# A change to a kernel

A Trainium2 kernel in raw Bass. Each change is traced through the code before it is run; then its result is given, and at the end why.

## The inputs

From the reference program:

~~~python
D_MODEL = 1024
BATCH = 1
SEQ = 512
DEPTH = 2
CHUNK = 64
RMS_EPS = 1e-6
DN_WIDTH = D_MODEL // 2
DN_DHEAD = 128
DN_HEADS = DN_WIDTH // DN_DHEAD
DN_CONV = 4
SA_WIDTH = D_MODEL // 4
SA_DHEAD = 64
SA_HEADS = SA_WIDTH // SA_DHEAD
SA_DKV = SA_DHEAD
IDX_HEADS = 4
IDX_DHEAD = 64
IDX_TOPK_MAX = 256
Q_BLOCK = 128
HG_WIDTH = D_MODEL // 4
HG_DHEAD = 64
HG_HEADS = HG_WIDTH // HG_DHEAD
D_MIX = DN_WIDTH + SA_WIDTH + HG_WIDTH
D_FF = 2816
FFN_CONV = 3
SPLIT_SIZES = (DN_WIDTH, DN_WIDTH, DN_WIDTH, DN_WIDTH, DN_HEADS, DN_HEADS,
               SA_WIDTH, SA_DKV, SA_DKV, IDX_HEADS * IDX_DHEAD, IDX_DHEAD, IDX_HEADS,
               HG_WIDTH, HG_WIDTH, HG_WIDTH, HG_WIDTH)
D_IN = sum(SPLIT_SIZES)
SPLIT_POINTS = tuple(int(p) for p in np.cumsum(SPLIT_SIZES)[:-1])
HEAD_DIM = 64
LRU_WIDTH = D_MODEL // 2
LRU_BLOCKS = LRU_WIDTH // HEAD_DIM
SB_HEADS = D_MODEL // 256
FOX_HEADS = D_MODEL // 256
SB_WIDTH = SB_HEADS * HEAD_DIM
CONV_WIDTH = 4
LRU_C = 8.0
def setup_inputs(seed=0):
    out = dict(first_inputs(seed))
    for name, value in second_inputs(seed + 1).items():
        if name != "x":
            out[name + "_2"] = value
    return out
def setup_inputs(seed=0):
    import zlib
    import numpy as np
    out = dict(_drawn_inputs(seed))
    spreads = {}
    factors = {'hg_lb': 7.337,
     'hg_norm': 2.996,
     'b_fgate_2': 34.216,
     'conv_b_2': 2.889,
     'b_rgate_2': 57.214,
     'b_igate_2': 32.888,
     'g_qk_2': 3.513}
    for name, (base, spread) in spreads.items():
        noise = np.random.default_rng([zlib.crc32(name.encode()), seed]).standard_normal(out[name].shape)
        drawn = base * np.exp(spread * noise) if base else spread * noise
        out[name] = __import__('jax').numpy.asarray(drawn.astype(out[name].dtype))
    for name, factor in factors.items():
        out[name] = (out[name] * factor).astype(out[name].dtype)
    return out
~~~

## The kernel

This version passes the check below. Parts that the changes do not touch are left out, as marked.

~~~python
from contextlib import ExitStack, contextmanager
import concourse.bass as bass
from concourse import mybir
F32 = mybir.dt.float32
F32R = mybir.dt.float32r
I32 = mybir.dt.int32
ALU = mybir.AluOpType
ACT = mybir.ActivationFunctionType
AX = mybir.AxisListType.X
P = 128
T = 512
NT = T // P
# ... lines 13 to 15 left out
C = 64
NC = T // C
# ... lines 18 to 33 left out
HGQ, HGF, HGI, HGG = 2764, 3020, 3276, 3532
# ... lines 35 to 49 left out
HEADS = range(4)
# ... lines 51 to 74 left out
B_TAP, B_DNC, B_DNN, B_HGN, B_LB = 0, 2 * NF, 2 * NF + 48, 2 * NF + 49, 2 * NF + 50
# ... lines 76 to 79 left out
        self.sem = ctx.enter_context(nc.semaphore(name))
# ... lines 81 to 84 left out
    def next(self, eng, n=1):
        at = self.seen.setdefault(id(eng), [0, 0])
        at[1] += n
        eng.wait_ge(self.sem, at[0] + at[1])
# ... lines 89 to 114 left out
def program(nc, a, out):
    ctx = ExitStack()
    with ctx:
        def sb(name, *shape, dt=F32):
            return ctx.enter_context(nc.sbuf_tensor(name, list(shape), dt))
        def ev(name):
            return Event(nc, ctx, name)
        ps = ctx.enter_context(nc.psum_tensor("ps", [P, 8, 512], F32))
# ... lines 123 to 128 left out
        std = sb("std", P, T)
        rstd = sb("rstd", P, T)
        ident = sb("ident", P, P)
# ... lines 132 to 143 left out
        epsc = sb("epsc", P, 1)
# ... lines 145 to 187 left out
        dnT = take(12, T)
        zT = take(4, T)
# ... lines 190 to 195 left out
        hgq = take(2, T)
        hgf = take(2, T)
        hgg = take(2, T)
        hgi = take(NT, 256)
        ol = [rounded("ol1", at[0], 8, T)]
        oT = take(8, T)
        at_bet = at[0]
        bet = take(T)
# ... lines 204 to 227 left out
        gtmp = saqi[:, 0, :]
# ... lines 229 to 238 left out
        qe = [take(T // 2) for m in range(2)]
# ... lines 240 to 243 left out
        hqd, hkd, kdT = wide(kb, 0), wide(kb, 1), wide(kd, 0)
        hgl = sav[:, 0, 0:2 * NC].rearrange("p (q c) -> p q c", q=2)
        hS = arena[:, at_bet:at_bet + 2 * T].rearrange("p (c q d) -> p c q d", c=NC, q=2)
        ho = dnT[:, 9:11, :]
        yT = dnT[:, 0:8, :]
        hk = [saq[:, q, :] for q in range(2)]
        hb = [saqi[:, q, :] for q in range(2)]
        hs = [hgf[:, q, :] for q in range(2)]
        he = [sak, saki]
# ... lines 253 to 267 stand in the diff
        sbq = take(2, T)
        sbk = take(4, T)
# ... lines 270 to 272 left out
        ol.append(rounded("ol2", at[0], 8, T))
# ... lines 274 to 325 left out
        dve_order = ev("dve_order")
        act_order = ev("act_order")
# ... lines 328 to 330 left out
        mm_free = ev("mm_free")
        bc_done = ev("bc_done")
        bc_used = ev("bc_used")
        sq_ready = ev("sq_ready")
        sq_used = ev("sq_used")
        std_done = ev("std_done")
        rec_done = ev("rec_done")
# ... lines 338 to 355 left out
        ix_used = ev("ix_used")
# ... lines 357 to 364 left out
        g_in = ev("g_in")
        g_abs = ev("g_abs")
        g_soft = ev("g_soft")
# ... lines 368 to 383 left out
        hg_eb = ev("hg_eb")
        hg_qd = ev("hg_qd")
        hg_b = ev("hg_b")
        hg_sub = ev("hg_sub")
        hg_exp = ev("hg_exp")
        hg_qk = ev("hg_qk")
        hg_gram = ev("hg_gram")
# ... lines 391 to 396 stand in the diff
        hg_kd = ev("hg_kd")
        hg_turn = ev("hg_turn")
        hg_turned = ev("hg_turned")
        hg_ds = ev("hg_ds")
        hg_s = ev("hg_s")
        hg_o = ev("hg_o")
        hg_oc = ev("hg_oc")
        mix_ready = ev("mix_ready")
        o_set = ev("o_set")
        o_hi = ev("o_hi")
        o_lo = ev("o_lo")
# ... lines 408 to 438 left out
        small2_copied = ev("small2_copied")
        small_loaded = ev("small_loaded")
        in_mixers = [bc_done, bc_used, ix_go, s_raw, s_turn, small_hi, small_lo, small_done, v_raw, v_turn, v_copied,
# ... lines 442 to 448 stand in the diff
                     pad_ready, small2_copied]
        x_in = a["x"]
# ... lines 451 to 464 left out
        def _(sp):
# ... lines 466 to 468 left out
            def slot(halves, i=None):
# ... lines 470 to 475 left out
                for dst, src in halves(p):
                    sp.dma_start(dst, src).then_inc(w_loaded[p].sem, 16)
# ... lines 478 to 508 left out
            def rows(dst, src, part):
                sp.dma_start(dst, src).then_inc(p_loaded[part].sem, 16)
# ... lines 511 to 541 left out
            for l in range(DEPTH):
# ... lines 543 to 552 left out
                    for o in range(DEPTH):
                        rows_2(o, 2)
                slot(lambda p: [(wring[:, p, 0, :, :], w[:, :, SAK:SAK + P])])
# ... lines 556 to 562 stand in the diff
                    slot(cols(wo, c, c + P))
                ffn(at_layer(up1, l), dn1[bass.ds(l, 1)].rearrange("l f d -> (l f) d"))
            for l in range(DEPTH):
# ... lines 566 to 584 left out
        def _(g):
# ... lines 586 to 641 left out
            for l in range(DEPTH):
                for n in range(POOL_SPLITS):
                    p, h = (11 + n // 2) % 2, n % 2
                    if n == POOL_SPLITS - 2:
# ... lines 646 to 650 left out
                        for m in range(BY_POOL, HG_ITEMS):
                            L = LEVELS[m // 2]
# ... lines 653 to 702 left out
        def _(s):
            link = Order(s, act_order)
            n_sq = [0]
            n_norm = [0]
# ... lines 707 to 714 left out
            def split(i=None, whole=False, first=None):
                p, half = place[1] % 2, place[2]
                if half == 0:
                    turn = place[0] + place[1] // 2
                    s.wait_ge(w_loaded[p].sem, (turn + 1 if i is None else turn + i + 1) * 48)
                mm_done.ring(s, 2)
                if first:
                    first()
                s.activation(wh[:, n_split[0] % 2, :, :], wring[:, p, half, :, :], ACT.Copy).then_inc(w_hi.sem, 1)
                n_split[0] += 1
                place[1] += 1 if half or whole else 0
                place[2] = 0 if half or whole else 1
# ... lines 727 to 786 left out
            def softmax(lgb, prb, mxb, smb, pTb, beside=None):
                def exp(i):
# ... lines 789 to 792 left out
                    s.activation(prb[:, i % 4, 0:K], lgb[:, i % 4, 0:K], ACT.Exp, scale=-1.0,
                                 bias=mxb[:, i % 4:i % 4 + 1], accum_out=smb[:, i % 4, 0:1])\
# ... lines 795 to 857 left out
            for l in range(DEPTH):
# ... lines 859 to 875 left out
                def relu(i):
                    ix_done.next(s)
                    if i and i % 4 == 0:
                        ix_used.next(s)
                    K = (i // 4 + 2) * P
                    s.activation(rl[:, i % 4, 0:K], ps[:, 4 + i % 4, 0:K], ACT.Relu).then_inc(ix_relu.sem, 1)
                def tap(j):
                    if j >= 2:
                        s.wait_ge(silu_done.sem, j - 1)
                    s.activation(cbuf[:, j % 2, :], ps[:, j % 4, :], ACT.Copy,
                                 scale=par[:, 1, B_DNC + 36 + j:B_DNC + 37 + j]).then_inc(conv_tap.sem, 1)
# ... lines 887 to 896 stand in the diff
                    split(first=lambda: tap(j) if j < 12 else keep(j))
                    if 1 <= j < 12:
# ... lines 899 to 902 left out
                    if 8 <= j < 16:
                        square(dnT[:, j - 8, :])
                    if j == 13 and not l:
# ... lines 906 to 934 stand in the diff
                        s.activation(hs[q], hs[q], ACT.Ln, scale=lb[:, 1, q:q + 1], bias=lb[:, 2, q:q + 1])\
                            .then_inc(hg_b.sem, 1)
                softmax(lg, pr, mx, sm, pT, rates)
                for q in range(2):
                    s.activation(hk[q], hk_in[q], ACT.Copy, scale=lb[:, 1, q:q + 1]).then_inc(act_order.sem, 1)
                act_order.next(s, 2)
                g_cols.next(s)
                s.activation(egcol[:, :, :], gcol[:, :, 0:4], ACT.Exp).then_inc(g_ecol.sem, 1)
                def decay(m):
                    if m >= HG_ITEMS:
                        return
                    hg_sub.next(s)
# ... lines 947 to 961 stand in the diff
                for h in HEADS:
                    s.wait_ge(dn_v.sem, dn_count("C", h))
                    s.activation(eg[:, h % 2, :], ps[:, dn_bank("G", h), :], ACT.Exp).then_inc(dn_exp.sem, 1)
                    s.activation(decc[h % 2], decc[h % 2], ACT.Exp).then_inc(dn_exp.sem, 1)
                    if h < 2:
                        decay(h)
                for j in range(5):
                    parted(j)
                    decay(j + 2)
                def uw(h, *keys):
                    for key in keys:
                        s.wait_ge(dn_p.sem, dn_count(*key))
                        src = ps[:, dn_bank(*key), :]
                        if key[0] == "U":
                            dst = dnT[:, 8 + key[1], :]
                        else:
                            dst = dnT[:, 4 + 2 * key[1]:6 + 2 * key[1], :]\
                                .rearrange("p h (n e c) -> p h n e c", n=NT, e=2)[:, :, :, key[2], :]
                            src = src.rearrange("p (h n c) -> p h n c", h=2, n=NT)
                        s.activation(dst, src, ACT.Copy).then_inc(dn_a.sem, 1)
                parted(5)
# ... lines 983 to 985 left out
                        decay(7)
                for c in range(NC):
# ... lines 988 to 1005 stand in the diff
                    s.wait_ge(rec_done.sem, n_norm[0])
                    n_norm[0] += 1
                    s.activation(std[0:N, 0:cols], ps[0:N, 7, 0:cols], ACT.Sqrt, bias=epsc[0:N, 0:1], scale=1.0 / n)\
# ... lines 1009 to 1025 stand in the diff
                            hg_oc.next(s)
                            square(ho[:, q, :])
                    o_set.next(s)
                    high_part(oT, k)
                deviation(P, 16, C)
                for k in (6, 7):
                    o_set.next(s)
                    high_part(oT, k)
                def y_square(k):
                    split()
# ... lines 1036 to 1045 left out
            for l in range(DEPTH):
# ... lines 1047 to 1056 left out
                def down_square(d):
                    if d == 1:
                        link(s.activation(hgw[:, 0:4], par[:, 1, B2_LAM:B2_LAM + 4], ACT.Abs))
                        s.activation(hgw[:, 4:8], hgw[:, 0:4], ACT.Exp, scale=-1.0).then_inc(g_abs.sem, 1)
# ... lines 1061 to 1069 left out
                s.activation(wsh[:, :, :], wsm[:, :, :], ACT.Copy).then_inc(small_hi.sem, 1)
                s.preload_act_table_set("natural_log_exp_and_others")
                def gate(j):
                    lr_gates.next(s)
                    s.activation(lr_t[j], ps[:, 5, :], ACT.Sigmoid, bias=par[:, 1, B2_BR + j:B2_BR + j + 1])\
                        .then_inc(act_order.sem, 1)
# ... lines 1076 to 1079 left out
                    s.activation(lr_t[j], lr_t[j], ACT.Tanh, scale=hgw[:, 12 + j:13 + j]).then_inc(lr_tanh.sem, 1)
                for n in range(3, 21):
# ... lines 1082 to 1084 left out
                    if n == 4:
# ... lines 1086 to 1088 left out
                        s.activation(ftmp[0:4, :], ftmp[0:4, :], ACT.Ln, bias=1.0).then_inc(ff_ln.sem, 1)
# ... lines 1090 to 1096 left out
                    if n == 17:
                        for j in range(4):
                            lr_rec.next(s)
                            s.activation(lr_t[j], lr_t[j], ACT.Sqrt).then_inc(lr_root.sem, 1)
# ... lines 1101 to 1176 left out
        def _(pe):
# ... lines 1178 to 1180 left out
            n_sq = [0]
            n_norm = [0]
# ... lines 1183 to 1236 left out
            def first_out(lo, half, ks, begin=False):
                if begin:
                    first[half] = parts_ready(True), bank()
                w, b = first[half]
                for k in ks:
                    m = product(ps[:, b, :], wh[:, w, k, :], hh[:, k, :], wl[:, w, k, :], lo[:, k, :],
                                begin and k == ks[0], k == KD - 1)
                if ks[-1] == KD - 1:
                    m.then_inc(mm_done.sem, 1)
# ... lines 1246 to 1273 left out
            def stair_part(m, n):
                R = NT * n
                sq_ready.next(pe)
                if m == 0 and n_norm[0]:
                    pe.wait_ge(std_done.sem, n_norm[0])
                for t in range(NT):
                    j = NT * m + t
                    i = pe.matmul(ps[0:R, 7, 0:P], stair[:, 31 - j:31 - j + R],
                                  sq[:, n_sq[0] % 4, t * P:(t + 1) * P], start=j == 0, stop=j == R - 1)
                i.then_inc(sq_used.sem, 1)
                n_sq[0] += 1
# ... lines 1285 to 1445 left out
            for l in range(DEPTH):
# ... lines 1447 to 1496 left out
                pe.wait_ge(mm_free.sem, mm_free.seen[id(pe)][0] + mm_free.seen[id(pe)][1] + 2)
                def beside(i):
                    m = i // 2
                    if i % 2 and m < 8:
                        if m == 0:
                            pe.wait_ge(v_copied.sem, 1)
                            pe.wait_ge(rec_done.sem, n_norm[0])
                        else:
                            pe.wait_ge(bc_used.sem, m)
# ... lines 1506 to 1509 left out
                        x.then_inc(bc_done.sem, 1)
# ... lines 1511 to 1514 left out
                    if i == 17:
                        g_cum.next(pe)
                        pe.wait_ge(bc_used.sem, 8)
# ... lines 1518 to 1527 left out
                def ring(*key):
                    n = DN_AT[key]
                    if n >= DN_RING:
                        by, count = DN_DONE[DN_KEYS[n - DN_RING]]
                        pe.wait_ge(dn_a.sem if by == "ACT" else dn_v.sem, count)
# ... lines 1533 to 1561 left out
                def gates(h):
                    pe.matmul(ps[:, ring("G", h), :], hsel[:, h, :], gg[:, :], start=True, stop=True)\
                        .then_inc(dn_p.sem, 1)
# ... lines 1565 to 1578 stand in the diff
                        else:
                            n = 2 * (m % 2) + i
                            k = hk[(m - HG_ITEMS) // 2][:, n * P:(n + 1) * P]
                        g_ = pe.matmul(ps[:, b, i * w:(i + 1) * w], k, q_[:, i * w:(i + 1) * w],
                                       start=True, stop=True)
                    g_.then_inc(hg_gram.sem, 1)
                dn_q.next(pe)
                turn(ring("LA"), lambda n: level[:, 1 + n, :])
                pe.transpose(ps[:, ring("LB"), 0:P], level[:, 5, :], ident[:]).then_inc(dn_p.sem, 1)
# ... lines 1588 to 1640 left out
                pe.wait_ge(dn_a.sem, 8)
                for c in range(NC):
                    r, n, par_ = C * (c % 2), c // 2, c % 2
                    bo = 5 + c % 2
                    for g_ in range(2):
                        pe.wait_ge(rc_s.sem, 1 if c == 0 else 1 + 4 * (c - 1) + 2 * g_ + 2)
                        for h in (2 * g_, 2 * g_ + 1):
                            m = pe.matmul(ps[r:r + C, 1 + g_, (h % 2) * P:(h % 2 + 1) * P],
                                          dnT[:, 4 + h, c * C:(c + 1) * C], S[:, c % 2, h, :], start=True, stop=True)
                        m.then_inc(rc_ws.sem, 1)
                    for g_ in range(2):
                        rc_u.next(pe)
                        if c == NC - 1:
                            continue
                        for h in (2 * g_, 2 * g_ + 1):
# ... lines 1656 to 1661 stand in the diff
                        pe.matmul(ps[:, bo, h * C:(h + 1) * C], S[:, c % 2, h, :], dnT[:, h, c * C:(c + 1) * C],
                                  start=True, stop=False)
                        m = pe.matmul(ps[:, bo, h * C:(h + 1) * C], u[:, par_, h, :], qkm[:, h, n, :],
                                      start=False, stop=True)
# ... lines 1666 to 1702 stand in the diff
                            r = 64 * (h % 2)
                            pe.matmul(ps[r:r + 64, HG_INTRA[q], n * P:(n + 1) * P], hgi[:, n, h * 64:h * 64 + 64],
                                      Ah[q][:, n, r * 2:r * 2 + P], start=True, stop=True)
                def inter(q):
                    for c in range(NC):
                        for r in (0, 64):
# ... lines 1709 to 1720 stand in the diff
                        c = 8 * q + 2 * n
                        i = pe.matmul(ps[:, 7, c:c + 2], sq[:, n_sq[0] % 4, n * P:(n + 1) * P], bdones[:, 0:P:64],
                                      start=True, stop=True)
                    i.then_inc(sq_used.sem, 1)
                    n_sq[0] += 1
                def cast(q):
                    for n in range(NT):
                        for e in range(2):
                            c = 8 * q + 2 * n + e
# ... lines 1730 to 1743 stand in the diff
                cast(1)
                pe.wait_ge(o_more.sem, 2)
                first_out(ol[0], 0, (2, 3))
                first_out(ol[0], 1, (2, 3))
                rest_out(ol[0])
# ... lines 1749 to 1752 left out
            for l in range(DEPTH):
# ... lines 1754 to 1759 left out
                def column_sums(m):
                    sq_ready.next(pe)
                    if m == 0:
                        pe.wait_ge(std_done.sem, n_norm[0])
# ... lines 1764 to 1767 left out
                    i.then_inc(sq_used.sem, 1)
# ... lines 1769 to 1814 left out
                def scores(h):
                    q = h // 2
                    if h == 0:
                        at = mm_free.seen[id(pe)]
                        pe.wait_ge(mm_free.sem, at[0] + at[1] + 4)
# ... lines 1820 to 1892 left out
        def _(v):
# ... lines 1894 to 1907 left out
            n_sq = [0]
            half = [0, 0]
            def split(whole=False):
                p, h = half
                w = n_split[0] % 2
                n_split[0] += 1
                w_hi.next(v)
                v.tensor_tensor(wl[:, w, :, :], wring[:, p, h, :, :], wh[:, w, :, :].bitcast(F32), ALU.subtract)\
                    .then_inc(w_lo.sem, 1)
                if h or whole:
                    v.drain().then_inc(w_free[p].sem, 1)
                    half[:] = [1 - p, 0]
                else:
                    half[1] = 1
# ... lines 1922 to 1930 left out
            def row_roots(n):
                std_done.next(v)
                v.reciprocal(rstd[0:NT * n, 0:P], std[0:NT * n, 0:P]).then_inc(rec_done.sem, 1)
                rec_done.next(v)
# ... lines 1935 to 2000 left out
            def softmax(lgb, prb, mxb, smb, mask, dst, beside=None):
# ... lines 2002 to 2009 left out
                def scale(i):
# ... lines 2011 to 2044 left out
            def ffn(dst, evicted, conv_first=False, ada=False, squares=True, last=False):
# ... lines 2046 to 2049 left out
                def later(i, j, h):
                    act_tap.next(v)
                    b, dst = filled(), conv[:, h, j, :]
# ... lines 2053 to 2057 left out
                def parted(i, j):
                    k = bass.ds(i * (2 * T) + j * T, T)
                    link(v.tensor_copy(ah[:, k], conv[:, 0, j, :]))
                    v.tensor_tensor(al[:, k], conv[:, 0, j, :], ah[:, k].bitcast(F32), ALU.subtract)\
                        .then_inc(act_ready.sem, 1)
# ... lines 2063 to 2165 left out
            for l in range(DEPTH):
# ... lines 2167 to 2212 left out
                v.sem_inc(g_in.sem, 1)
                def choice():
                    for t in range(1, NT):
# ... lines 2216 to 2222 left out
                        v.sem_inc(ix_used.sem, 1)
# ... lines 2224 to 2237 left out
                for j in range(12):
                    conv_tap.next(v)
                    b, dst = filled(), cbuf[:, j % 2, :]
# ... lines 2241 to 2259 left out
                v.wait_ge(silu_done.sem, 13)
                def turned(b, dst):
# ... lines 2262 to 2272 stand in the diff
                        link(v.scalar_tensor_tensor(gg[0:4, :], gg[0:4, :], 0.0, gtmp[0:4, :], ALU.max, ALU.add))
                    if i == 3:
                        turned(2, hgi[:, :, P:2 * P])
# ... lines 2276 to 2281 left out
                    if i % 2 == 0 and 2 <= i < 18:
                        j = i // 2 - 1
                        bc_done.next(v)
                        v.scalar_tensor_tensor(dnT[:, j, :], dnT[:, j, :], P ** -0.5 if j < 4 else 1.0,
                                               ps[:, BESIDE, :], ALU.mult, ALU.mult).then_inc(bc_used.sem, 1)
# ... lines 2287 to 2298 left out
                def exponent(m):
                    if m >= BY_POOL:
                        return
                    L = LEVELS[m // 2]
                    src = hb[m % 2].rearrange("p (n c) -> p n c", c=2 * L)
                    if m >= 2:
                        v.wait_ge(hg_qk.sem, 2 * (m - 1))
                    v.tensor_tensor(he[m % 2].rearrange("p (n c) -> p n c", c=2 * L), src,
                                    src[:, :, L - 1:L].broadcast_to([P, T // (2 * L), 2 * L]), ALU.subtract)\
                        .then_inc(hg_sub.sem, 1)
                def scaled(m):
# ... lines 2310 to 2312 left out
                    v.tensor_tensor(qe[q].rearrange("p (n c) -> p n c", c=L), cut(hgq[:, q, :], L)[:, :, 1, :],
                                    e4[:, :, 1, :], ALU.mult).then_inc(hg_qk.sem, 1)
                    v.tensor_tensor(cut(kk[q], L)[:, :, 0, :], cut(hk[q], L)[:, :, 0, :],
                                    e4[:, :, 0, :], ALU.mult).then_inc(hg_qk.sem, 1)
                def selected(m):
                    v.wait_ge(hg_gram.sem, m + 1)
                    if m >= 2:
                        v.wait_ge(hg_pred.sem, m - 1)
                    if m < HG_ITEMS:
                        i, q = m // 2, m % 2
                        L, src = LEVELS[i], ps[:, GRAM[q], :]
                        dst = Ah[q].rearrange("p n (h b o c) -> p (n h) b o c", h=2, o=2, c=L)
                        mask = level[:, i, :].rearrange("p (b o c) -> p b o c", o=2, c=L)[:, None, :, 1, :]
                        v.copy_predicated(dst[:, :, :, 1, :], mask.bitcast(I32).broadcast_to([P, 8, 64 // L, L]),
# ... lines 2327 to 2333 stand in the diff
                exponent(0)
                exponent(1)
# ... lines 2336 to 2390 left out
                for i in range(1, 6):
# ... lines 2392 to 2406 left out
                    if i == 1:
                        v.wait_ge(ah_clear.sem, 3)
# ... lines 2409 to 2426 left out
                v.wait_ge(dn_a.sem, 8)
# ... lines 2428 to 2430 left out
                for c in range(NC):
# ... lines 2432 to 2438 left out
                    if c == NC - 1:
                        continue
                    if c < NC - 2:
                        scaled(6 + c)
                    for g_ in range(2):
                        rc_ds.next(v)
                        for h in (2 * g_, 2 * g_ + 1):
                            v.scalar_tensor_tensor(S[:, 1 - c % 2, h, :], S[:, c % 2, h, :], egl[:, h, c:c + 1],
# ... lines 2447 to 2468 stand in the diff
                        at_ = ((c - 1) // 2) * P + q * 64
                        i = v.scalar_tensor_tensor(hS[:, c, q, :], hS[:, c - 1, q, :], hgl[:, q, c - 1:c],
                                                   ps[:, STATES[(c - 1) % 2], at_:at_ + 64], ALU.mult, ALU.add)
                    if c < NC - 1:
# ... lines 2473 to 2478 stand in the diff
                                           ps[:, FACTORS[h], :], ALU.mult, ALU.mult).then_inc(bc_used.sem, 1)
                    v.wait_ge(bc_used.sem, 9 + h)
# ... lines 2481 to 2492 stand in the diff
                for k in (2, 3):
                    v.wait_ge(o_hi.sem, k + 3)
                    v.tensor_tensor(ol[0][:, k, :], oT[:, k, :], hh[:, k, :].bitcast(F32), ALU.subtract)\
                        .then_inc(o_more.sem, 1)
                std_done.next(v)
                v.reciprocal(rstd[:, 0:16], std[:, 0:16]).then_inc(rec_done.sem, 1)
                rec_done.next(v)
                hg_oc.next(v, 2)
                for q in range(2):
# ... lines 2502 to 2504 left out
                    v.tensor_tensor(oT[:, 6 + q, :], ho[:, q, :], hgg[:, q, :], ALU.mult).then_inc(o_set.sem, 1)
# ... lines 2506 to 2525 left out
            for l in range(DEPTH):
# ... lines 2527 to 2612 left out
                def fx_norm(m):
                    dst, src = fxq if m < 2 else fxk, fxraw[:, m, :]
# ... lines 2615 to 2789 left out
~~~

## The check

Each version is built for the chip and then run in the instruction-level simulator with its race detector on. The run must end, and the outputs must be finite and agree with the reference within bounds. A version can fail by a data race, a semaphore race, a deadlock, NaN or inf, wrong values, a read of memory that it has not written, or a refusal by the build. The simulator fills memory that was never written with NaN and refuses most reads of bytes that still belong to an earlier tile.

## Change 1, to the kernel above

~~~diff
--- before.py
+++ after.py
@@ -253,15 +253,14 @@
         hk_in = [oT[:, 6 + q, :] for q in range(2)]
         qm = [oT[:, m, :] for m in range(2)]
         kk = [oT[:, 2 + m, :] for m in range(2)]
-        qm_last = [dnT[:, 4 + m, :] for m in range(4)]
         HG_ITEMS = 2 * len(LEVELS)
         GRAM = (0, 7)
-        GRAM_LAST = (2, 3)
-        FACTORS = (4, 7, 0, 1)
-        STATES = (5, 6)
-        HG_INTRA = (4, 7)
-        HG_INTER = (2, 3)
-        HG_FACTOR = (5, 6)
+        TURNS = (3, 4)
+        FACTORS = (0, 7, 5, 6)
+        STATES = (3, 4)
+        HG_INTRA = (1, 2)
+        HG_INTER = (3, 4)
+        HG_FACTOR = (3, 4)
         at[0] = 0
         uT = take(4, T)
         gT = take(4, T)
@@ -391,6 +390,7 @@
         hg_pred = ev("hg_pred")
         ah_clear = ev("ah_clear")
         dn_a = ev("dn_a")
+        hg_c = ev("hg_c")
         o_more = ev("o_more")
         hg_dec = ev("hg_dec")
         hg_edec = ev("hg_edec")
@@ -442,7 +442,7 @@
                      conv_done, conv_tap, silu_done, ix_done, ix_relu, ix_used, lg_done, lg_max, at_exp,
                      at_norm, at_turn, at_copied, at_pv, at_out, g_in, g_abs, g_soft, g_cum, g_turn, g_cols,
                      g_ecol, dn_q, dn_p, dn_v, dn_exp, dn_r, rc_ws, rc_u, rc_o, rc_ds, rc_s, rc_oc, hg_ke,
-                     hg_eb, hg_qd, o_set, o_hi, o_lo, hg_b, hg_sub, hg_exp, hg_qk, hg_gram, hg_pred, ah_clear, dn_a, o_more, hg_dec, hg_edec,
+                     hg_eb, hg_qd, o_set, o_hi, o_lo, hg_b, hg_sub, hg_exp, hg_qk, hg_gram, hg_pred, ah_clear, dn_a, hg_c, o_more, hg_dec, hg_edec,
                      hg_kd, hg_turn, hg_turned, hg_ds, hg_s, hg_o, hg_oc, mix_ready, fx_raw, g_gelu, lr_gates,
                      lr_sig, lr_tanh, lr_y, lr_u, lr_rec, lr_root, nr_used, o2_early, sb_abs, sb_e1, sb_z,
                      sb_sp, sb_l, sb_p, sb_min, sb_exp, sb_w, sb_pv, sb_out, sb_used, ff_in, ff_ln, ff_sel,
@@ -556,7 +556,7 @@
                 slot(cols(w, SAQ, SAQ + P))
                 for c in range(DNQ, DNBA, 2 * P):
                     slot(cols(w, c, c + P))
-                for c in (HGQ, HGF, HGG, HGI):
+                for c in (HGQ, HGG, HGF, HGI):
                     slot(cols(w, c, c + P))
                 wo = at_layer(wo1, l)
                 for c in range(0, D, 2 * P):
@@ -887,10 +887,16 @@
                 def silu(j):
                     conv_done.next(s)
                     s.activation(dnT[:, j, :], cbuf[:, j % 2, :], ACT.Silu).then_inc(silu_done.sem, 1)
-                kept = [zT[:, j, :] for j in range(4)] + [x[:, j, :] for x in (hgq, hgf, hgg) for j in range(2)]
+                kept = [zT[:, j, :] for j in range(4)] + [x[:, j, :] for x in (hgq, hgg) for j in range(2)]
                 def keep(j):
-                    s.activation(kept[j - 12], ps[:, j % 4, :], ACT.Copy if j in (18, 19) else ACT.Silu)\
-                        .then_inc(mm_free.sem, 1)
+                    if j < 20:
+                        s.activation(kept[j - 12], ps[:, j % 4, :], ACT.Silu).then_inc(mm_free.sem, 1)
+                    else:
+                        if j == 20:
+                            s.wait_ge(ix_used.sem, 3)
+                        s.activation(hk_in[j - 20], ps[:, j % 4, :], ACT.Sigmoid, scale=-1.0)
+                        s.activation(hs[j - 20], ps[:, j % 4, :], ACT.Sigmoid)
+                        s.drain().then_inc(mm_free.sem, 1)
                 for j in range(22):
                     if j == 12:
                         silu(11)
@@ -906,29 +912,23 @@
                         s.wait_ge(pt_copied.sem, 3)
                         s.activation(cact[:, :], cs[:, :], ACT.Silu).then_inc(c_act.sem, 1)
                 s.drain().then_inc(silu_done.sem, 1)
+                g_in.next(s)
+                s.activation(bet[0:4, :], bet[0:4, :], ACT.Sigmoid).then_inc(act_order.sem, 1)
+                act_order.next(s)
+                s.wait_ge(sq_used.sem, n_sq[0])
+                s.activation(std[0:32, 0:P], ps[0:32, 7, 0:P], ACT.Sqrt, bias=epsc[0:32, 0:1])\
+                    .then_inc(std_done.sem, 1)
+                n_norm[0] += 1
+                s.preload_act_table_set("natural_log_exp_and_others")
                 raw(cbuf[:, 0, :], 2, 1)
-                g_in.next(s)
                 link(s.activation(head[:, 3:4], head[:, 0:1], ACT.Exp))
                 if not l:
                     s.wait_ge(pt_copied.sem, 4)
                     s.activation(hgw[:, 8:12], hgw[:, 4:8], ACT.Exp).then_inc(c_act.sem, 1)
                 link(s.activation(gtmp[0:4, :], gg[0:4, :], ACT.Abs))
                 link(s.activation(gtmp[0:4, :], gtmp[0:4, :], ACT.Exp, scale=-1.0))
-                link(s.activation(gtmp[0:4, :], gtmp[0:4, :], ACT.Ln, bias=1.0))
-                s.activation(bet[0:4, :], bet[0:4, :], ACT.Sigmoid).then_inc(g_soft.sem, 1)
-                s.wait_ge(ix_used.sem, 3)
-                for q in range(2):
-                    s.activation(hk_in[q], hgf[:, q, :], ACT.Sigmoid, scale=-1.0).then_inc(act_order.sem, 1)
-                act_order.next(s, 2)
-                for q in range(2):
-                    s.activation(hs[q], hgf[:, q, :], ACT.Sigmoid).then_inc(act_order.sem, 1)
-                act_order.next(s, 2)
-                s.wait_ge(sq_used.sem, n_sq[0])
-                s.activation(std[0:32, 0:P], ps[0:32, 7, 0:P], ACT.Sqrt, bias=epsc[0:32, 0:1])\
-                    .then_inc(std_done.sem, 1)
-                n_norm[0] += 1
+                s.activation(gtmp[0:4, :], gtmp[0:4, :], ACT.Ln, bias=1.0).then_inc(g_soft.sem, 1)
                 raw(cbuf[:, 1, :], 3, 0)
-                s.preload_act_table_set("natural_log_exp_and_others")
                 def rates(i):
                     if 10 <= i < 12:
                         q = i - 10
@@ -947,15 +947,15 @@
                     link(s.activation(he[m % 2], he[m % 2], ACT.Abs))
                     s.activation(he[m % 2], he[m % 2], ACT.Exp, scale=-1.0).then_inc(hg_exp.sem, 1)
                 def parted(m):
+                    if m >= 2:
+                        s.wait_ge(hg_gram.sem, m - 1)
                     if m < HG_ITEMS:
-                        if m >= 2:
-                            s.wait_ge(hg_gram.sem, m - 1)
                         hg_qk.next(s, 2)
-                        c, src, dst = 64, qe[m % 2], qm[m % 2]
+                        c, src = 64, qe[m % 2]
                     else:
                         q, half = (m - HG_ITEMS) // 2, m % 2
-                        c, src, dst = P, hgq[:, q, half * T // 2:(half + 1) * T // 2], qm_last[m - HG_ITEMS]
-                    dst = dst.rearrange("p (n h c) -> p n h c", h=2, c=c)
+                        c, src = P, hgq[:, q, half * T // 2:(half + 1) * T // 2]
+                    dst = qm[m % 2].rearrange("p (n h c) -> p n h c", h=2, c=c)
                     for h in range(2):
                         s.activation(dst[:, :, h, :], src.rearrange("p (n c) -> p n c", c=c), ACT.Copy,
                                      scale=bdones[:, 64 * h:64 * h + 1]).then_inc(hg_ke.sem, 1)
@@ -988,18 +988,29 @@
                     if c < NC - 2:
                         parted(6 + c)
                         decay(8 + c)
-                    if c == NC - 2:
+                    if c == 4:
                         for q in range(2):
                             s.activation(hqd[:, q, :], hb[q], ACT.Exp).then_inc(hg_eb.sem, 1)
+                    if c == 5:
+                        parted(12)
+                    if c == 6:
+                        parted(13)
+                        for q in range(2):
+                            hg_dec.next(s)
+                            s.activation(hkd[:, q, :], hkd[:, q, :], ACT.Exp).then_inc(hg_edec.sem, 1)
+                    if c == 7:
+                        parted(14)
+                        parted(15)
+                        for q in range(2):
+                            hg_turn.next(s)
+                            s.activation(kdT[:, q, :], ps[:, TURNS[q], :], ACT.Copy).then_inc(hg_turned.sem, 1)
                     rc_o.next(s)
                     s.activation(oraw[:, :, c * C:(c + 1) * C],
                                  ps[:, 5 + c % 2, 0:256].rearrange("p (h c) -> p h c", h=4),
                                  ACT.Copy).then_inc(rc_oc.sem, 1)
-                    if c == NC - 2:
-                        for q in range(2):
-                            hg_dec.next(s)
-                            s.activation(hkd[:, q, :], hkd[:, q, :], ACT.Exp).then_inc(hg_edec.sem, 1)
+                    if c == 6:
                         s.preload_act_table_set("sqrt_and_others")
+                        split()
                 rc_oc.next(s, NC)
                 def deviation(N, cols, n):
                     s.wait_ge(sq_used.sem, n_sq[0])
@@ -1009,17 +1020,14 @@
                         .then_inc(std_done.sem, 1)
                 for h in HEADS:
                     square(oraw[:, h, :])
-                for q in range(2):
-                    hg_turn.next(s)
-                    s.activation(kdT[:, q, :], ps[:, q, :], ACT.Copy).then_inc(hg_turned.sem, 1)
-                deviation(4 * NT, P, P)
-                for m in range(4):
-                    parted(HG_ITEMS + m)
-                split()
                 split()
                 s.wait_ge(at_out.sem, 16)
                 for k in (4, 5):
                     high_part(oT, k)
+                deviation(4 * NT, P, P)
+                for q in range(2):
+                    hg_o.next(s)
+                    s.activation(ho[:, q, :], ps[:, HG_INTER[q], :], ACT.Copy).then_inc(hg_c.sem, 1)
                 for k in range(4):
                     if k == 2:
                         for q in range(2):
@@ -1565,14 +1573,9 @@
                     spread(ring("C", h), h, gg[:, :])
                 def gram(m):
                     hg_ke.next(pe, 2)
-                    if m < HG_ITEMS:
-                        if m >= 2:
-                            pe.wait_ge(hg_pred.sem, m - 1)
-                        b, w, q_ = GRAM[m % 2], P, qm[m % 2]
-                    else:
-                        if m >= HG_ITEMS + 2:
-                            pe.wait_ge(hg_pred.sem, m - 1)
-                        b, w, q_ = GRAM_LAST[m % 2], 2 * P, qm_last[m - HG_ITEMS]
+                    if m >= 2:
+                        pe.wait_ge(hg_pred.sem, m - 1)
+                    b, w, q_ = GRAM[m % 2], P if m < HG_ITEMS else 2 * P, qm[m % 2]
                     for i in range(T // w):
                         if m < HG_ITEMS:
                             k = kk[m % 2][:, i * P:(i + 1) * P]
@@ -1656,6 +1659,13 @@
                             m = pe.matmul(ps[:, 3 + g_, (h % 2) * P:(h % 2 + 1) * P], kd[:, h, n, :], u[:, par_, h, :],
                                           start=True, stop=True)
                         m.then_inc(rc_ds.sem, 1)
+                    if c == NC - 1:
+                        for q in range(2):
+                            hg_kd.next(pe)
+                            for n_ in range(NT):
+                                i = pe.transpose(ps[:, TURNS[q], n_ * P:(n_ + 1) * P],
+                                                 hkd[:, q, n_ * P:(n_ + 1) * P], ident[:])
+                            i.then_inc(hg_turn.sem, 1)
                     if c >= 2:
                         pe.wait_ge(rc_oc.sem, c - 1)
                     for h in range(4):
@@ -1666,37 +1676,10 @@
                     m.then_inc(rc_o.sem, 1)
                     if c < NC - 2:
                         gram(6 + c)
-                for q in range(2):
-                    hg_kd.next(pe)
-                    for n in range(NT):
-                        i = pe.transpose(ps[:, q, n * P:(n + 1) * P], hkd[:, q, n * P:(n + 1) * P], ident[:])
-                    i.then_inc(hg_turn.sem, 1)
-                pe.wait_ge(hg_pred.sem, HG_ITEMS)
-                for h in HEADS:
-                    stair_part(h, 4)
-                n_norm[0] += 1
-                hg_turned.next(pe, 2)
-                for c in range(NC):
-                    n, r = c // 2, 64 * (c % 2)
-                    for h in range(4):
-                        ro, q = 64 * (h % 2), h // 2
-                        i = pe.matmul(ps[ro:ro + 64, STATES[c % 2], n * P + q * 64:n * P + q * 64 + 64],
-                                      kdT[r:r + 64, q, n * P + ro:n * P + ro + 64],
-                                      hgi[r:r + 64, n, h * 64:h * 64 + 64], start=True, stop=True)
-                i.then_inc(hg_ds.sem, 1)
-                gram(HG_ITEMS)
-                gram(HG_ITEMS + 1)
-                pe.wait_ge(rec_done.sem, n_norm[0])
-                for h in HEADS:
-                    for t in range(NT):
-                        j = NT * h + t
-                        i = pe.matmul(ps[:, FACTORS[h], t * P:(t + 1) * P], ident[:, j:j + 1].broadcast_to([P, P]),
-                                      rstd[:, 0:P], start=True, stop=True)
-                    i.then_inc(bc_done.sem, 1)
-                gram(HG_ITEMS + 2)
-                gram(HG_ITEMS + 3)
+                    else:
+                        gram(2 * c)
+                        gram(2 * c + 1)
                 def intra(q):
-                    pe.wait_ge(bc_used.sem, 9 + q)
                     pe.wait_ge(hg_pred.sem, HG_ITEMS + 2 * q + 2)
                     for n in range(NT):
                         for h in (2 * q, 2 * q + 1):
@@ -1709,12 +1692,31 @@
                             i = pe.matmul(ps[r:r + 64, HG_INTER[q], c * C:(c + 1) * C], hS[r:r + 64, c, q, :],
                                           hqd[r:r + 64, q, c * C:(c + 1) * C], start=True, stop=True)
                     i.then_inc(hg_o.sem, 1)
+                hg_turned.next(pe, 2)
+                for c in range(NC):
+                    n, r = c // 2, 64 * (c % 2)
+                    for h in range(4):
+                        ro, q = 64 * (h % 2), h // 2
+                        i = pe.matmul(ps[ro:ro + 64, STATES[c % 2], n * P + q * 64:n * P + q * 64 + 64],
+                                      kdT[r:r + 64, q, n * P + ro:n * P + ro + 64],
+                                      hgi[r:r + 64, n, h * 64:h * 64 + 64], start=True, stop=True)
+                i.then_inc(hg_ds.sem, 1)
                 intra(0)
                 intra(1)
+                for h in HEADS:
+                    stair_part(h, 4)
+                n_norm[0] += 1
                 hg_s.next(pe)
                 hg_qd.next(pe, 2)
                 inter(0)
                 inter(1)
+                pe.wait_ge(rec_done.sem, n_norm[0])
+                for h in HEADS:
+                    for t in range(NT):
+                        j = NT * h + t
+                        i = pe.matmul(ps[:, FACTORS[h], t * P:(t + 1) * P], ident[:, j:j + 1].broadcast_to([P, P]),
+                                      rstd[:, 0:P], start=True, stop=True)
+                    i.then_inc(bc_done.sem, 1)
                 def sums(q):
                     sq_ready.next(pe)
                     for n in range(NT):
@@ -1730,14 +1732,15 @@
                             i = pe.matmul(ps[64 * e:64 * e + 64, HG_FACTOR[q], n * P:(n + 1) * P],
                                           rstd[:, c:c + 1].broadcast_to([P, 64]), ident[:], start=True, stop=True)
                     i.then_inc(bc_done.sem, 1)
-                pe.wait_ge(bc_used.sem, 12)
+                pe.wait_ge(bc_used.sem, 9)
                 pe.wait_ge(o_lo.sem, 2)
                 first_out(ol[0], 0, (4, 5), True)
+                pe.wait_ge(o_lo.sem, 4)
+                first_out(ol[0], 0, (0, 1))
+                pe.wait_ge(bc_used.sem, 10)
                 sums(0)
                 sums(1)
                 n_norm[0] += 1
-                pe.wait_ge(o_lo.sem, 4)
-                first_out(ol[0], 0, (0, 1))
                 first_out(ol[0], 1, (4, 5, 0, 1), True)
                 pe.wait_ge(rec_done.sem, n_norm[0])
                 cast(0)
@@ -2262,11 +2265,10 @@
                     v_turn.next(v)
                     v.tensor_copy(dst, ps[:, b, :].rearrange("p (n c) -> p n c", n=NT)).then_inc(v_copied.sem, 1)
                 pick(4)
+                row_roots(8)
                 pick(4)
                 turned(BESIDE, hgi[:, :, 0:P])
                 def beside(i):
-                    if i == 0:
-                        row_roots(8)
                     if i == 1:
                         g_soft.next(v)
                         link(v.tensor_scalar(head[:, 3:4], head[:, 3:4], -1.0, None, ALU.mult))
@@ -2327,7 +2329,7 @@
                                           src.rearrange("p (a b c) -> p a b c", a=8, c=L)).then_inc(hg_pred.sem, 1)
                     else:
                         q, half = (m - HG_ITEMS) // 2, m % 2
-                        src = ps[:, GRAM_LAST[half], :]
+                        src = ps[:, GRAM[half], :]
                         v.copy_predicated(Ah[q][:, 2 * half:2 * half + 2, :].rearrange("p n (h c) -> p (n h) c", h=2),
                                           ident[:, None, :].bitcast(I32).broadcast_to([P, NT, P]),
                                           src.rearrange("p (a b) -> p a b", a=NT)).then_inc(hg_pred.sem, 1)
@@ -2447,22 +2449,24 @@
                                                    ps[:, 3 + g_, (h % 2) * P:(h % 2 + 1) * P],
                                                    ALU.mult, ALU.add).then_inc(rc_s.sem, 1)
                     selected(5 + c)
-                    if c == NC - 2:
+                    if c == 5:
                         for q in range(2):
                             v.tensor_tensor(hkd[:, q, :].rearrange("p (n c) -> p n c", c=C),
                                             chunk_end(hb[q]).broadcast_to([P, NC, C]),
                                             hb[q].rearrange("p (n c) -> p n c", c=C), ALU.subtract)\
                                 .then_inc(hg_dec.sem, 1)
-                for q in range(2):
-                    hg_edec.next(v)
-                    v.tensor_tensor(hkd[:, q, :], hk[q], hkd[:, q, :], ALU.mult).then_inc(hg_kd.sem, 1)
+                    if c == 6:
+                        for q in range(2):
+                            hg_edec.next(v)
+                            v.tensor_tensor(hkd[:, q, :], hk[q], hkd[:, q, :], ALU.mult).then_inc(hg_kd.sem, 1)
+                selected(HG_ITEMS)
+                selected(HG_ITEMS + 1)
                 for q in range(2):
                     hg_eb.next(v)
                     link(v.tensor_copy(hgl[:, q, :, None], chunk_end(hqd[:, q, :])))
                     v.tensor_tensor(hqd[:, q, :], hgq[:, q, :], hqd[:, q, :], ALU.mult).then_inc(hg_qd.sem, 1)
-                row_roots(4)
-                selected(HG_ITEMS)
-                selected(HG_ITEMS + 1)
+                selected(HG_ITEMS + 2)
+                selected(HG_ITEMS + 3)
                 hg_ds.next(v)
                 for c in range(1, NC):
                     for q in range(2):
@@ -2473,6 +2477,7 @@
                         link(i)
                     else:
                         i.then_inc(hg_s.sem, 1)
+                row_roots(4)
                 def normed(h):
                     bc_done.next(v)
                     v.scalar_tensor_tensor(oraw[:, h, :], oraw[:, h, :], par[:, 1, B_DNN:B_DNN + 1],
@@ -2481,12 +2486,8 @@
                     v.tensor_tensor(oT[:, h, :], oraw[:, h, :], zT[:, h, :], ALU.mult).then_inc(o_set.sem, 1)
                 normed(0)
                 normed(1)
-                selected(HG_ITEMS + 2)
-                selected(HG_ITEMS + 3)
                 for q in range(2):
-                    hg_o.next(v)
-                    v.tensor_copy(ho[:, q, :], ps[:, HG_INTER[q], :]).then_inc(dve_order.sem, 1)
-                    dve_order.next(v)
+                    hg_c.next(v)
                     v.tensor_tensor(ho[:, q, :], ho[:, q, :], ps[:, HG_INTRA[q], :], ALU.add).then_inc(hg_oc.sem, 1)
                 normed(2)
                 normed(3)
~~~

### Trace

1. Hunks in order.
- Buffer and bank names: `qm_last` and `GRAM_LAST` go. `TURNS` = `STATES` = `HG_INTER` = `HG_FACTOR` = (3, 4), `HG_INTRA` = (1, 2), `FACTORS` = (0, 7, 5, 6).
- New event `hg_c`, also listed in `in_mixers`.
- Weight order becomes HGQ, HGG, HGF, HGI.
- ScalarE `keep`: j = 20, 21 write sigmoids into `hk_in` and `hs`, behind `ix_used` 3.
- ScalarE: `bet` sigmoid and the `std` root precede `raw`.
- `parted`: one form, into `qm[m % 2]`.
- ScalarE chunk loop: `hqd` at c=4, parted 12–15 at c=5..7, `hkd` exp and a `split` at c=6, `kdT` at c=7. After it, `ho` copied on ScalarE.
- TensorE: gram 12–15 and the turns inside the loop. Then states, intra, stairs, inter, factors, with new waits `bc_used` 9 and 10.
- VectorE: `row_roots(8)` earlier, `hkd` at c=5 and 6, selected 12–15 and `row_roots(4)` moved, `ho` add from `hg_c`.

2. Columns. j=16,17 fill `hgq`, 18,19 `hgg`, 20,21 the forget gate. HGI stays last, so `raw` is unaffected. Each j still gives one `mm_free`; for 20 and 21 it rides on `s.drain()` behind both reads of the bank, so TensorE cannot overwrite early. Later ScalarE reads of `hk_in` and `hs` sit behind that drain, which waits for the engine to go idle.

3. Can `s.wait_ge(ix_used.sem, 3)` at j=20 block for ever? VectorE does `v.sem_inc(ix_used.sem, 1)` once per t=1..3 in `choice`. VectorE later waits `silu_done` 13, which ScalarE gives only after j=21. A third increment behind that wait would be a cycle. The calls of `choice` and `pick` before it are in omitted lines, so this stays open. The old wait lay after the drain and proves nothing here. It is the main residue.

4. `std` before `raw`: ScalarE waits `sq_used` for the eight squares, issued at j=8..15. If TensorE issued a stair part behind a wait for `raw` this would block, and those lines are left out too. `g_in` is raised before VectorE's conv loop. The `bet` sigmoid increments `act_order` and `act_order.next(s)` consumes it. `g_soft` now comes from Ln alone, later on ScalarE than that wait, so VectorE sees `bet` too. `row_roots(8)` needs only this `std`, which no longer depends on `raw`.

5. Gram chain, `HG_ITEMS` = 12 (selected(5+c) ends at 11 for c=6).
- c=0: gram(6), parted(6).
- c=5: parted(11), then parted(12) waits `hg_gram` 11, gram(10), which ended c=4.
- c=6: parted(13) waits 12, from gram(11) of c=5. TensorE gram(12), (13) need `hg_pred` 11 and 12: selected(10) at VectorE c=5, selected(11) at c=6 before its `hg_edec` wait.
- c=7: parted(14), (15) wait 13 and 14, both from TensorE c=6. gram(14) wants `hg_pred` 13, from selected(12) just after VectorE's loop, which wants only `hg_gram` 13. No cycle.
Banks alternate 0, 7 and selected reads `GRAM[half]` with half = m % 2, agreeing. The view with c=128 gives n=2, h=2: 512 columns.

6. `hkd` and turns. VectorE c=5 writes `hkd` (`hg_dec`). ScalarE c=6 takes exp before `rc_o.next`. VectorE multiplies at the end of c=6 (`hg_kd`). TensorE c=7 transposes into 3, 4. Were those banks still being read? At c=7, g_=1 TensorE has waited `rc_s` ≥ 1+24+2+2 = 29, all state updates of c=6. `kdT` overlays `kd`; its last reads are TensorE's c=6 products, older than the turns, and MATMULs complete in program order as the Trainium skill says on TensorE. ScalarE c=7 waits `hg_turn`, and TensorE reaches it without needing ScalarE's c=7. No loop forms.

7. `hqd` at c=4 and `hkd` at c=5 overlay `kb`. `uw` makes ScalarE wait on `dn_p` for the keys it is given, and VectorE waits `dn_a` 8 before the loop. Any omitted reader of `kb` cannot be checked. Exp on `hkd` precedes the sqrt table preload.

8. The early `split()` waits only on `w_loaded` and `mm_done.ring(s, 2)`. Call order stays the same, so slots do.

9. States use 3, 4 after `hg_turned` 2, both copies done. Intra uses 1, 2; their last readers are VectorE's c=7 `u`, covered by `rc_u.next(pe)`. The removed `bc_used` 9+q guarded old `FACTORS` 4, 7 and has no object now. Intra(1) waits `hg_pred` 16, which also frees banks 0 and 7 for factors and stairs. That covers the removed `hg_pred` 12 wait.

10. Inter writes 3, 4 after `hg_s`, raised by the last update (c=7, q=1). The q=0 update carries no increment, but VectorE is strict FIFO, and both read bank `STATES[0]`. `hg_qd` 2 covers `hqd`. ScalarE copies to `ho` on `hg_o`. `ho` is dnT[9:11], whose U rows were last read for `rc_u`, before inter on TensorE. `hg_c` then lets VectorE add one PSUM input to one SBUF input; intra precedes inter, so its data is there.

11. Factors wait `rec_done`. Bank 7's stairs were read by ScalarE before `std_done`, hence before that. Banks 5, 6: squares follow `rc_oc.next(s, NC)`, and TensorE took `sq_ready`. Are normed targets free? oT[0], oT[1] held `qm`; selected(15) waited `hg_gram` 16, so grams 14 and 15 are over.

12. First output. Counting j % 4 past 22 products and two raws gives banks 0 and 1. Bank 0 was factor 0: `bc_used` 9 closes it. Sums write bank 7, factor 1: `bc_used` 10. Half 1 in bank 1 comes after sums, whose squares follow `hg_oc`, thus after both intra reads. Cast into 3, 4 follows ScalarE's copies along the same chain. `o_lo` 4 needs k=4, 5, 0, 1, requiring normed(0), (1) only. What `rest_out` does with bank 3 is left out; if the first halves' k=6, 7 come before other products, the casts have been read.

13. Tail liveness. ScalarE: squares, `split`, deviation, `hg_o`. TensorE: states, intra, stairs, `hg_s`, inter. VectorE: selected 15, `hg_ds`, states, `row_roots(4)`. Each waits on an earlier item elsewhere, so the order closes.

14. Forecast: no printed line shows a race or cycle. The riskiest new access is inter's write of banks 3 and 4 just read as states, closed by `hg_s.next(pe)`. Among the open points are the j=20 `ix_used` wait and the earlier `sq_used` wait, both able only to hang. A pass is expected.

Verdict before the run: it passes the check (chance of passing: 73 in 100).

### Result

The version passed the check. It also gave the right result on a Trainium2 chip.

## Why change 1 passed

A near version failed with a semaphore race:

~~~text
SemaphoreRace: DVE (I-20057) waits for semaphore $212 hg_oc >= 2, which can be met by Activation (I-3214) (incremented it to 2) and also by DVE (I-20055) (incremented it to 3): on hardware the wait may pass after either.
~~~

From that version to this one:

~~~diff
--- before.py
+++ after.py
@@ -391,4 +391,5 @@
         ah_clear = ev("ah_clear")
         dn_a = ev("dn_a")
+        hg_c = ev("hg_c")
         o_more = ev("o_more")
         hg_dec = ev("hg_dec")
@@ -442,5 +443,5 @@
                      at_norm, at_turn, at_copied, at_pv, at_out, g_in, g_abs, g_soft, g_cum, g_turn, g_cols,
                      g_ecol, dn_q, dn_p, dn_v, dn_exp, dn_r, rc_ws, rc_u, rc_o, rc_ds, rc_s, rc_oc, hg_ke,
-                     hg_eb, hg_qd, o_set, o_hi, o_lo, hg_b, hg_sub, hg_exp, hg_qk, hg_gram, hg_pred, ah_clear, dn_a, o_more, hg_dec, hg_edec,
+                     hg_eb, hg_qd, o_set, o_hi, o_lo, hg_b, hg_sub, hg_exp, hg_qk, hg_gram, hg_pred, ah_clear, dn_a, hg_c, o_more, hg_dec, hg_edec,
                      hg_kd, hg_turn, hg_turned, hg_ds, hg_s, hg_o, hg_oc, mix_ready, fx_raw, g_gelu, lr_gates,
                      lr_sig, lr_tanh, lr_y, lr_u, lr_rec, lr_root, nr_used, o2_early, sb_abs, sb_e1, sb_z,
@@ -1027,8 +1028,7 @@
                 for q in range(2):
                     hg_o.next(s)
-                    s.activation(ho[:, q, :], ps[:, HG_INTER[q], :], ACT.Copy).then_inc(hg_oc.sem, 1)
+                    s.activation(ho[:, q, :], ps[:, HG_INTER[q], :], ACT.Copy).then_inc(hg_c.sem, 1)
                 for k in range(4):
                     if k == 2:
-                        hg_oc.next(s, 2)
                         for q in range(2):
                             hg_oc.next(s)
@@ -2488,7 +2488,6 @@
                 normed(1)
                 for q in range(2):
-                    v.wait_ge(hg_oc.sem, q + 1)
+                    hg_c.next(v)
                     v.tensor_tensor(ho[:, q, :], ho[:, q, :], ps[:, HG_INTRA[q], :], ALU.add).then_inc(hg_oc.sem, 1)
-                hg_oc.next(v, 2)
                 normed(2)
                 normed(3)
~~~

The place that could most easily have broken is the new hand-off of `ho`. ScalarE now copies the inter banks into `ho`, and VectorE adds the intra banks in place. The line that keeps it right is `hg_c.next(v)`: only ScalarE's two copies increment `hg_c`, so the q = 1 wait at 2 can be met only by the second copy. `hg_oc` is then incremented by VectorE's two adds alone, and ScalarE takes them one by one before `square(ho[:, q, :])`.

In the near version both engines incremented `hg_oc`: two copies and two adds. VectorE's `v.wait_ge(hg_oc.sem, q + 1)` asks for 2 at q = 1. One copy plus the q = 0 add also makes 2, while `ho[:, 1, :]` is still uncopied. The message names this: `hg_oc >= 2` can be met by Activation I-3214 or by DVE I-20055. I-20055 is likely the q = 0 add and I-20057 likely the q = 1 wait. Though `hg_oc.next(v, 2)` there also asked for 2, it comes after both adds.

The rule, that one wait value must not be reachable without the increment it was meant for, through another engine's increment with nothing ordering the two, comes from the message. The near version on a chip: not run.

The trace in hindsight. The forecast was right. Step 10 decided it: it names `hg_c` as what lets VectorE add. It does not ask whether another engine also raises that count, which was the real danger, and step 14 ranks the bank 3 and 4 write higher.

Step 5 is false where it says selected(12) "wants only `hg_gram` 13": `v.wait_ge(hg_pred.sem, m - 1)` asks for 11 as well, met by VectorE's own selected(10), so the conclusion stands.

Steps 3, 4, 7, 9 and 12 rested on left-out lines: the `choice` calls, the stair calls, `kb` readers, the `u` reads, and `bank()` with `rest_out`. The run ended, so the possible hangs of steps 3 and 4 did not occur.

To carry over. When a step of a chain moves to another engine, list every engine that increments the semaphore it signals; if two do, check whether each wait value can be reached without the increment it was meant for.
